# A transformer block mixing RWKV, selective attention and a gated FFN

A Trainium2 kernel in Tile, and a series of changes to it. Each change is traced through the code, then its result is given.

The kernel works on two token halves of 512: projections, an RWKV branch, attention over keys chosen by an indexer, a gated merge and a gated FFN, with float32 operands split into high and low parts for three-product matmuls. Generators in `fill` are advanced by `pump(n)`, which spends the credits that each yield names, so the work of one half is traced between the steps of another stage. The PE runs in code order under `tc.manual_schedule`, while other engines take ready work in any order that the tracked dependencies allow. `joint` computes the third FFN group for both halves with shared products, reading the scaled activations that `scaled` left in `z0` and in `d_z`. Tagged tiles share a few slots: two each for `whi` and `wlo`, three for `wst` and `acc`, four for `tmp`.

## The inputs

The reference program's inputs, by name, type and shape:

~~~text
x: float32 [1, 1024, 1024]
norm1_g: float32 [1024]
w_in: float32 [1024, 5960]
tshift_mu: float32 [1792]
w_decay_up: float32 [64, 512]
w0: float32 [512]
a_up: float32 [64, 512]
a0: float32 [512]
g_up: float32 [128, 512]
k_k: float32 [512]
k_a: float32 [512]
r_k: float32 [8, 64]
lnx_g: float32 [512]
lnx_b: float32 [512]
w_o_rwkv: float32 [512, 1024]
w_o_att: float32 [512, 1024]
w_out: float32 [1024, 1024]
norm2_g: float32 [1024]
w_ffn_in: float32 [1024, 5632]
w_ffn_out: float32 [2816, 1024]
normf_g: float32 [1024]
~~~

## The kernel

This version passes the check below. Parts that the changes do not touch are left out, as marked.

~~~python
import math
from collections import deque
from contextlib import ExitStack, nullcontext
import numpy as np
import concourse.bass as bass
import concourse.tile as tile
from concourse import mybir
from concourse._compat import with_exitstack
F32 = mybir.dt.float32
F32R = mybir.dt.float32r
BF16 = mybir.dt.bfloat16
I32 = mybir.dt.int32
I16 = mybir.dt.int16
U16 = mybir.dt.uint16
I8 = mybir.dt.int8
AF = mybir.ActivationFunctionType
ALU = mybir.AluOpType
AX = mybir.AxisListType
D = 1024
S = 1024
HT = 512
NFF = 22
GROUPS = [(0, 8), (8, 8), (16, 6)]
JOINT = 2
TOPK = 256
C1 = math.exp(-0.5)
NEG = -3.0e38
BIG = 1.0e30
CT_R, CT_K, CT_V, CT_WA, CT_GD = 0, 4, 8, 12, 13
CT_Q, CT_AK, CT_AV = 14, 18, 22
CT_IQ, CT_IK = 26, 30
CT_GA, CT_GB = 31, 39
NCT = 47
P_N1, P_N2, P_NF, P_MU, P_W0, P_A0, P_KK, P_KA, P_LG, P_LB, P_RK = 0, 8, 16, 24, 38, 42, 46, 50, 54, 58, 62
NPAR = 66
K_ID, K_ONE, K_CAUS = range(3)
@with_exitstack
def block_kernel(ctx: ExitStack, tc: tile.TileContext, ins: dict, outT: bass.AP, outR: bass.AP, stop=None, dbg=None):
    nc = tc.nc
    V, A, G, T, SY = nc.vector, nc.scalar, nc.gpsimd, nc.tensor, nc.sync
    cp = ctx.enter_context(tc.tile_pool(name="cp", bufs=1))
    wp = ctx.enter_context(tc.tile_pool(name="wp", bufs=2))
    tp = ctx.enter_context(tc.tile_pool(name="tp", bufs=4))
    dp = ctx.enter_context(tc.tile_pool(name="dp", bufs=1, space=bass.MemoryType.DRAM))
    psA = ctx.enter_context(tc.tile_pool(name="psA", bufs=3, space=bass.MemoryType.PSUM))
    psM = ctx.enter_context(tc.tile_pool(name="psM", bufs=5, space=bass.MemoryType.PSUM))
    par = cp.tile([128, NPAR], F32, name="par")
    omu = cp.tile([128, 14], F32, name="omu")
    rsk = cp.tile([128, 2, 4], F32, name="rsk")
    kc = cp.tile([128, 2, 128], F32, name="kc")
    state = cp.tile([128, 4, 64], F32, tag="S", name="S", bufs=2)
# ... lines 52 to 55 left out
    hb = cp.tile([128, 16], F32, name="hb")
# ... lines 57 to 59 left out
    mhalf = cp.tile([128, 16], F32, name="mhalf")
    V.memset(mhalf, -0.5)
    widx = cp.tile([128, 8, 8], F32, name="widx")
    halo = cp.tile([128, 14], F32, name="halo")
    smp = ctx.enter_context(tc.tile_pool(name="smp", bufs=1, side="right"))
    smp.tile([128, 48], F32, name="edge")
    def scratch(name, shape):
        return [dp.tile(shape, F32, name=f"{name}{h}") for h in range(2)]
    d_rw = {ct: dp.tile([n, 128, S], F32, name=f"d_rw{ct}")
# ... lines 69 to 77 left out
    d_z = dp.tile([8, 128, HT], F32, name="d_z")
    d_ya = scratch("d_ya", [4, 128, HT])
    d_yb = scratch("d_yb", [4, 128, HT])
    d_s = dp.tile([4, 2, HT], F32, name="d_s")
    d_bs = [dp.tile([2, 4, 256], F32, name=f"d_bs{q}") for q in range(4)]
    d_n = [dp.tile([64, 32, 32], F32, name=f"d_n{q}") for q in range(4)]
    d_w = [dp.tile([64, 32, 32], F32, name=f"d_w{q}") for q in range(4)]
    def acc():
        return psA.tile([128, HT], F32, tag="acc", name="acc")
    def mix():
        return psM.tile([128, HT], F32, tag="mix", name="mix")
    def tmp():
        return tp.tile([128, HT], F32, tag="tmp", name="tmp")
    def split(hi, lo, x):
        A.activation(hi, x, AF.Copy)
        V.tensor_tensor(lo, x, hi.bitcast(F32), op=ALU.subtract)
    wq = [SY]
    def raw_weights(src, nk=8):
        st = wp.tile([128, nk, 128], F32, tag="wst", name="wst", bufs=3)
        wq[0].dma_start(st, src)
        return st
    def weights(src, nk=8, rush=True, st=None, pool=None):
        with tc.high_priority() if rush else nullcontext():
            if st is None:
                st = raw_weights(src, nk)
            hi, lo = ((pool or wp).tile([128, nk, 128], F32R, tag=tag, name=tag, bufs=8 if pool else None)
                      for tag in ("whi", "wlo"))
            split(hi, lo, st)
        return hi, lo
# ... lines 107 to 119 left out
    def mm3_last(pss, ws, act, nk, tok=slice(0, HT), within=False):
        ahi, alo = act
        def terms(i, ks, js=range(3)):
            ps, (whi, wlo) = pss[i], ws[i]
            for j in js:
                w, a = ((whi, ahi), (wlo, ahi), (whi, alo))[j]
                for k in ks:
                    T.matmul(ps, w[:, k, :], a[:, k, tok], start=k == 0 and j == 0, stop=k == nk - 1 and j == 2)
                yield len(ks)
        n = len(pss) - within
        for i in range(n):
            yield from terms(i, range(nk - 1))
        if within:
            yield from terms(n, range(nk - 1), range(2))
        for i in range(n):
            yield from terms(i, range(nk - 1, nk))
        if within:
            yield from terms(n, range(nk - 1), (2,))
            yield from terms(n, range(nk - 1, nk))
    fill = deque()
    credit = [0]
    def pump(n):
        credit[0] += n
        while credit[0] > 0 and fill:
            try:
                credit[0] -= abs(next(fill[0]))
            except StopIteration:
                fill.popleft()
        if not fill:
            credit[0] = 0
    beside = [None]
    def ticks(n, m):
        for i in range(m):
            pump(n * (i + 1) // m - n * i // m)
            next(beside[0], None)
    def run(*gens):
        for g in gens:
            for _ in g:
                pass
    def run_over(gen):
        for n in gen:
            if n < 0:
                pump(-n)
# ... lines 163 to 179 left out
    def act_tiles(pool, tag, tags=None):
        hi, lo = ((tags or (f"{tag}hi", f"{tag}lo"))[i] for i in range(2))
        return (pool.tile([128, 8, HT], F32R, tag=hi, name=f"{tag}hi"),
                pool.tile([128, 8, HT], F32R, tag=lo, name=f"{tag}lo"))
    def opened(side, name, **kw):
        stack = ExitStack()
        return stack, stack.enter_context(tc.tile_pool(name=name, bufs=1, side=side, reuse_waits="tile", **kw))
    class Rms:
        def __init__(self, h, tok=slice(0, HT)):
            self.h, self.tok, self.n = h, tok, (tok.stop - tok.start) // 128
            self.acc = tp.tile([128, HT], F32, tag="sacc", name="sacc", bufs=2)
# ... lines 191 to 198 left out
        def columns(self, rs2=None):
            ss, n = mix(), self.n
            for t in range(n):
                T.matmul(ss[:, 2 * t:2 * t + 2], self.acc[:, t * 128:(t + 1) * 128], ones[:, 0:2],
                         start=True, stop=True)
            rs = cp.tile([128, 4], F32, tag="rs", name="rs", bufs=1)
            V.tensor_scalar(rs[:, :n], ss[:, 0:2 * n:2], 1.0 / D, 1e-6, op0=ALU.mult, op1=ALU.add)
            if rs2 is None:
                rs2 = cp.tile([128, 4], F32, tag="rs2", name="rs2", bufs=1)
            G.tensor_tensor(rs2[:, :n], rs[:, :n], mhalf[:, :n], op=ALU.pow)
            self.rs2 = rs2
# ... lines 210 to 215 left out
        def row(self):
            rb = self.spread()
            row = tp.tile([128, HT], F32, tag="sacc", name="row", bufs=2)
            A.activation(row, rb, AF.Copy)
            return row
    def gsplit(hi, lo, x, gcol):
        g = par[:, gcol:gcol + 1]
        A.activation(hi, x, AF.Copy, scale=g)
        V.scalar_tensor_tensor(lo, x, g, hi.bitcast(F32), op0=ALU.mult, op1=ALU.subtract)
    def load_x(half, h, js):
        src = ins["xT"][:, half * HT:(half + 1) * HT].rearrange("(k p) t -> p k t", p=128)
        for j in js:
            SY.dma_start(h[:, j, :], src[:, j, :])
# ... lines 229 to 236 left out
    def stage(pool, dt=F32):
        return pool.tile([128, 2, HT], dt, tag="stg", name="stg", bufs=2)
# ... lines 239 to 248 left out
    def swapped(x):
        return x.rearrange("p (n s t) -> p n s t", s=2, t=64)
# ... lines 251 to 297 left out
    def first(us, xp, pj, cp2, cs):
        hs = [xp[half].tile([128, 8, HT], F32, tag=f"h{half}", name="h") for half in range(2)]
# ... lines 300 to 306 left out
        ws = [tuple(wp.tile([128, 8, 128], F32R, tag=tag, name=tag) for tag in ("whi", "wlo")) for _ in range(2)]
        sqs, raws = [], []
        for half, h in enumerate(hs):
# ... lines 310 to 331 left out
            raw = cp2.tile([128, HT], F32, tag=f"raw{half}", name="raw")
            A.activation(raw, pss[0], AF.Copy)
            wa = cp2.tile([128, HT], F32, tag=f"wa{half}", name="wa")
# ... lines 335 to 341 left out
        def shift():
# ... lines 343 to 345 left out
            SY.dma_start(d_rw[CT_WA][0], st.rearrange("p h t -> p (h t)"))
        def rest():
            for half in range(2):
                ik = rope_one(cs, raws[half][0], half)
                kst = stage(pj, F32R)
                split(kst[0:64, 0, :], kst[0:64, 1, :], ik[0:64, :])
                for i in range(2):
                    SY.dma_start(d_ik[half].rearrange("c (p s) t -> s p c t", s=2)[i],
                                 kst[32 * i:32 * i + 32, :, :].bitcast(F32))
        return sqs, scale, rest, shift, raws
    def proj_iq(us, pj, cs, between, sqs, scale, rest, shift, raws):
        off = 256
        sqs[0].columns(rsk[:, 0, :])
# ... lines 359 to 381 left out
    def proj_v(us, pj):
        def flip(raw, half, j):
            pt = mix()
            for t in range(4):
# ... lines 386 to 422 left out
    def rwkv_consts(p):
        ind = p.tile([128, 128], F32, name="ind")[:, 0:32]
        SY.dma_start(ind, ins["ind"])
        wup = p.tile([128, 512], F32, name="wup")
        SY.dma_start(wup, ins["wa_up"])
        gup = p.tile([128, 512], F32, name="gup")
        SY.dma_start(gup, ins["g_up"])
        rmask = p.tile([128, 256], F32, name="rmask")
        SY.dma_start(rmask, ins["rmask"])
        ind16 = p.tile([16, 512], F32R, name="ind16")
# ... lines 433 to 435 left out
        for tag, n in [("wa", 256), ("gd", 256), ("x0", 1024), ("x7", 1024), ("v", 1024), ("x1", 1024), ("x2", 1024),
                       ("x4", 1024), ("x5", 1024), ("x3", 1024), ("AR", 2048), ("rhs", 512), ("UV0", 1024),
                       ("UV1", 1024), ("BK0", 1024), ("BK1", 1024), ("x6", 1024)]:
            p.tile([128, n], F32, tag=tag, name=tag)
        cmask = p.tile([128, 192], F32, name="cmask")
        SY.dma_start(cmask, ins["cmask"])
        p.tile([128, 64], F32, name="edge")
        return cmask, wup, gup, rmask, ind, ind16
    def rwkv(half, p, consts, ready=None):
        cmask, wup, gup, rmask, ind, ind16 = consts
        def t4(tag, shape=(128, 4, 256)):
            return p.tile(list(shape), F32, tag=tag, name=tag)
        for q in range(2 * half, 2 * half + 2):
            c0 = q % 2 * 256
            def load(tag, ct, n):
                t = p.tile([128, n, 256], F32, tag=tag, name=tag)
                (G if q == 0 else SY).dma_start(t, d_rw[ct][:, :, q * 256:(q + 1) * 256].rearrange("c p t -> p c t"))
                return t
# ... lines 454 to 482 left out
            P = p.tile([128, 4, 4, 65], F32, tag="P", name="P")
# ... lines 484 to 488 left out
            PC = p.tile([128, 4, 4], F32, tag="PC", name="PC")
# ... lines 490 to 499 left out
            AR = p.tile([128, 4, 4, 2, 64], F32, tag="AR", name="AR")
# ... lines 501 to 508 left out
            nq = p.tile([128, 2, 128], F32, tag="rhs", name="nq")
# ... lines 510 to 517 left out
            nr = p.tile([128, 16], F32, tag="nr", name="nr")
# ... lines 519 to 521 left out
            nr2 = p.tile([128, 2, 2, 8], F32, tag="tw", name="nr2")
# ... lines 523 to 529 left out
            nrT = p.tile([16, 256], F32R, tag="rhs", name="nrT")
# ... lines 531 to 540 left out
            UV = [p.tile([128, 2, 512], F32, tag=f"UV{i}", name="UV") for i in range(2)]
# ... lines 542 to 554 left out
            BK = [p.tile([128, 2, 2, 4, 64], F32, tag=f"BK{c}", name="BK") for c in range(2)]
# ... lines 556 to 568 left out
            bs = p.tile([128, 256], F32, tag="wa", name="bs")
# ... lines 570 to 574 left out
            MT = []
            for c in range(4):
                pr, pa = divmod(c, 2)
                m = p.tile([128, 8, 128], F32, tag=f"x{c}", name="MT")
# ... lines 579 to 596 left out
            NAT = []
            for pr in range(2):
                n = p.tile([128, 2, 512], F32, tag=f"x{4 + pr}", name="NAT")
# ... lines 600 to 607 left out
            N = p.tile([128, 32, 32], F32, tag="x6", name="N")
            for par_ in range(2):
                SY.dma_start(N[64 * par_:64 * par_ + 64], d_n[q])
            W = p.tile([128, 16, 32], F32, tag="x7", name="W")
# ... lines 612 to 614 left out
            tw = p.tile([128, 160], F32, tag="tw", name="tw")
# ... lines 616 to 623 left out
            TT = p.tile([128, 2, 8, 64], F32, tag="BK0", name="TT")
            TZ = p.tile([128, 2, 2, 8, 32], F32, tag="BK1", name="TZ")
# ... lines 626 to 652 left out
            def inner(pr):
# ... lines 654 to 658 left out
                rhs = p.tile([128, 512], F32, tag="rhs", name="rhs")
# ... lines 660 to 694 left out
            for pr in range(2):
                yb = p.tile([128, 2, 512], F32, tag=("P", "x6")[pr], name="yb")
                yc, y2 = yb[:, 0, :], yb[:, 1, :]
                for pa in range(2):
# ... lines 699 to 706 left out
                    def tiles(x, y):
                        return y.rearrange("p (c t) -> p c t", c=4)[:, x::2, :]
# ... lines 709 to 734 left out
                    new = cp.tile([128, 4, 64], F32, tag="S", name="S", bufs=2)
# ... lines 736 to 747 left out
                mn = p.tile([128, 8], F32, tag="mn", name="mn", bufs=2)
# ... lines 749 to 754 left out
                vr = p.tile([128, 8], F32, tag="vr", name="vr", bufs=2)
                V.tensor_reduce(vr, y2.rearrange("p (h t) -> p h t", h=8), axis=AX.X, op=ALU.add)
                V.tensor_scalar(vr, vr, 1.0 / 64, 64e-5, op0=ALU.mult, op1=ALU.add)
                rs = p.tile([128, 8], F32, tag="yrs", name="yrs", bufs=2)
# ... lines 759 to 766 left out
    def pieces(n):
        m = -(-n // 512)
        return [(i * (n // m), n // m) for i in range(m)]
    blocks_of = [range(4 * h, 4 * h + 4) for h in range(2)]
    LATE = [7, 6]
    def masks(bp, p):
        caus = p.tile([128, 128], F32, name="caus")
        bias, kept = {}, {}
        for b in range(8):
            n = (b + 1) * 128
            if b in LATE:
                kept[b] = bp.tile([128, n], F32, name=f"kept{b}")
                bias[b] = kept[b].bitcast(BF16)[:, 0:n]
            else:
                bias[b] = bp.tile([128, n], BF16, name=f"bias{b}")
            if b < 2:
                V.memset(bias[b], 0.0)
        bp.tile([128, 16], F32, name="edge")
        return caus, bias, kept
    def scores(keep, p, caus, kept):
        SY.dma_start(caus, ins["consts"][:, K_CAUS, :])
        ik = p.tile([128, 2, S], F32R, name="ik")
# ... lines 789 to 793 left out
        for b in range(2, 8):
            n = (b + 1) * 128
            iq = p.tile([128, 8, 128], F32R, tag="iq", name="iq", bufs=2)
# ... lines 797 to 800 left out
            s = kept[b] if b in kept else keep.tile([128, n], F32, tag=f"sc{b}", name="sc")
            for c, w in pieces(n):
                for h in range(8):
# ... lines 804 to 806 left out
                    rl = p.tile([128, 512], F32, tag="rl", name="rl", bufs=3)
# ... lines 808 to 819 left out
    def image(s, t):
        si = s.bitcast(I32)
        V.tensor_scalar(t, si, 31, 0x7fffffff, op0=ALU.arith_shift_right, op1=ALU.bitwise_and)
        V.tensor_tensor(si, si, t, op=ALU.bitwise_xor)
    def select(p, xs, order, nv, bias, junk, junka, scratch):
        nb = len(order)
        def small(tag):
            return p.tile([128, nb], F32, tag=f"{tag}{nb}", name=tag)
# ... lines 828 to 886 left out
    def attend(half, p, bias):
        blocks, nk = blocks_of[half], (half + 1) * HT
        def load(hp, behind=None):
            eng = G
            k = p.tile([128, 2, 2, nk], F32R, tag="k", name="k", bufs=2)
# ... lines 892 to 898 left out
            v = p.tile([128, nk // 128, 128], F32, tag="v", name="v", bufs=2)
# ... lines 900 to 903 left out
        def load_q(hp, part):
            q = p.tile([128, 2, 256], F32R, tag="q", name="q", bufs=2 + 2 * half)
# ... lines 906 to 909 left out
        def logits(hp, bi, e, kqv, sm):
            k, q, v = kqv
            b = blocks[bi]
            n = (b + 1) * 128
            L = p.tile([128, nk], F32, tag="L", name="L", bufs=4)
            mx = smp.tile([128, 2], F32, tag="mx", name="mx", bufs=4)
            last = -NEG
            for ci, (c, w) in enumerate(pieces(n)):
                ps = mix()
                for i in range(2):
                    T.matmul(ps[:, :w], q[bi // 2][:, e, bi % 2 * 128:bi % 2 * 128 + 128], k[:, i, e, c:c + w],
                             start=i == 0, stop=i == 1)
                V.tensor_tensor_reduce(L[:, c:c + w], ps[:, :w], bias[b][:, c:c + w], -1.0, last,
                                       ALU.add, ALU.min, mx[:, ci:ci + 1])
                last = mx[:, ci:ci + 1]
            A.activation(L[:, :n], L[:, :n], AF.Exp, scale=-1.0, bias=last, accum_out=sm[:, bi, e:e + 1])
            return L
        def turn(bi, L):
            b, pts = blocks[bi], []
            for c in range(0, b + 1, 4):
                w = min(4, b + 1 - c)
                ps = mix()
                for j in range(w):
                    T.transpose(ps[:, j * 128:(j + 1) * 128], L[:, (c + j) * 128:(c + j + 1) * 128], ident)
                pt = p.tile([128, 4, 128], F32, tag="pt", name="pt", bufs=4 + 4 * half)
                A.activation(pt[:, :w, :], ps[:, :w * 128].rearrange("p (j t) -> p j t", j=w), AF.Copy)
                pts.append(pt)
            return pts
        def values(bi, pts, kqv, py):
            b, v = blocks[bi], kqv[2]
            for j in range(b, -1, -1):
                for e in range(2):
                    T.matmul(py[64 * e:64 * e + 64, bi * 128:(bi + 1) * 128], v[:, j, 64 * e:64 * e + 64],
                             pts[e][j // 4][:, j % 4, :], start=j == b, stop=j == 0)
        def close1(sm):
            ri = smp.tile([128, 2, 4], F32, tag="ri", name="ri", bufs=2)
            V.reciprocal(ri.rearrange("p e b -> p b e"), sm)
            return ri
        def close2(ri, py, hp):
# ... lines 949 to 958 left out
            y = p.tile([128, HT], F32, tag="y", name="y")
# ... lines 960 to 969 left out
        def close4(x, hp):
            rb, y = x
            V.tensor_tensor(rb, y, rb, op=ALU.mult)
            SY.dma_start(d_yb[half][hp], rb)
        def close(closing):
            step, hp, x = closing.pop()
            if step == 2:
                closing.append((3 if half else 4, hp, close2(x, pys[hp], hp)))
            elif step == 3:
                closing.append((4, hp, close3(x, hp)))
            else:
                close4(x, hp)
        kqv, sms, pys = {}, {}, {}
        units = [(hp, bi) for hp in range(4) for bi in range(4)]
        Ls, ptss, closing = {}, {}, []
        for i in range(len(units) + 2):
            if i < len(units):
                hp, bi = units[i]
                if i == 0:
                    kqv[hp] = load(hp)
                    load_q(hp, 0)
                    load_q(hp, 1)
                if bi == 2 and hp < 3:
                    kqv[hp + 1] = load(hp + 1, sms[hp][:, 0, :] if half else None)
                    load_q(hp + 1, 0)
                    load_q(hp + 1, 1)
                if bi == 0:
                    sms[hp] = smp.tile([128, 4, 2], F32, tag="sm", name="sm", bufs=3)
                Ls[i] = []
            for e in range(2):
                if i < len(units):
                    Ls[i].append(logits(hp, bi, e, kqv[hp], sms[hp]))
                    yield 5 if half else (bi + 3) // 2
                if 0 <= i - 1 < len(units):
                    ptss.setdefault(i - 1, []).append(turn(units[i - 1][1], Ls[i - 1][e]))
                    yield 4 if half else (units[i - 1][1] + 3) // 2
            if i >= 2:
                hp2, bi2 = units[i - 2]
                if bi2 == 0:
                    pys[hp2] = mix()
                values(bi2, ptss.pop(i - 2), kqv[hp2], pys[hp2])
                if bi2 == 3:
                    ri = close1(sms[hp2])
                yield 4 if half else bi2 + 1
                if bi2 == 3:
                    closing.append((2, hp2, ri))
                elif closing:
                    close(closing)
        while closing:
            yield -6
            close(closing)
    def merge(half, zp, zs, between=None):
        yt = yhi, ylo = act_tiles(zp, "y", ("s0", "s1"))
        mt = act_tiles(zp, "m", ("s2", "s3"))
        for j in range(8):
            t = ylo[:, j, :].bitcast(F32)
            SY.dma_start(t, (d_ya if j < 4 else d_yb)[half][j % 4])
            split(yhi[:, j, :], ylo[:, j, :], t)
        yield -30
        for d in range(8):
            w = weights(ins["w_o"][d])
            ga, gb = tmp(), tmp()
            SY.dma_start(ga, d_g[half][d])
            SY.dma_start(gb, d_g[half][8 + d])
            pa = acc()
            yield from mm3(pa, w, yt, nk=4)
            V.scalar_tensor_tensor(ga, ga, 1.0, pa, op0=ALU.add, op1=ALU.mult)
            pb = acc()
            yield from mm3(pb, w, yt, nk=4, wk=4, ak=4)
            V.scalar_tensor_tensor(gb, gb, 1.0, pb, op0=ALU.add, op1=ALU.mult)
            V.tensor_tensor(ga, ga, gb, op=ALU.add)
            A.activation(mt[0][:, d, :], ga, AF.Copy, scale=0.5)
            V.scalar_tensor_tensor(mt[1][:, d, :], ga, 0.5, mt[0][:, d, :].bitcast(F32), op0=ALU.mult,
                                   op1=ALU.subtract)
        yield -10
        h = zp.tile([128, 8, HT], F32, tag="s0", name="h")
        load_x(half, h, range(8))
        sq = Rms(h)
        zt = zhi, zlo = act_tiles(zp, "z", ("s1", "s3")) if half == 0 else (None, None)
        pss = []
        if half == 0:
            pss = [acc(), acc()]
            yield from mm3_last(pss, [weights(ins["w_out"][d]) for d in range(2)], mt, 8)
        for d in range(8):
            if d == 4 and between:
                between()
            if d < len(pss):
                ps = pss[d]
            else:
                ps = acc()
                yield from mm3(ps, weights(ins["w_out"][d]), mt)
            V.tensor_tensor(h[:, d, :], h[:, d, :], ps, op=ALU.add)
            if half == 0:
                A.activation(zhi[:, d, :], h[:, d, :], AF.Copy, scale=par[:, P_N2 + d:P_N2 + d + 1])
            SY.dma_start(d_h[half][d], h[:, d, :])
            sq.add(d)
        if half == 1:
            zs.extend((h, sq))
            return
        for d in range(8):
            V.scalar_tensor_tensor(zlo[:, d, :], h[:, d, :], par[:, P_N2 + d:P_N2 + d + 1],
                                   zhi[:, d, :].bitcast(F32), op0=ALU.mult, op1=ALU.subtract)
        zs.extend((zt, sq))
    def mm3_late(pss, ws, act):
        ahi, alo = act
        for ks in (range(7), range(7, 8)):
            for ps, (whi, wlo) in zip(pss, ws):
                for w in (whi, wlo):
                    for k in ks:
                        T.matmul(ps, w[:, k, :], ahi[:, k, :], start=k == 0 and w is whi, stop=False)
                    yield len(ks)
        for ps, (whi, _) in zip(pss, ws):
            for k in range(8):
                T.matmul(ps, whi[:, k, :], alo[:, k, :], start=False, stop=k == 7)
            yield 8
    def ffn_in(f, zs, gi):
        z, sq = zs[:2]
        g0, gn = GROUPS[gi]
        for j in range(gn):
            pg, pu = acc(), acc()
            src = [ins["w_ffn_in"][2 * (g0 + j) + i] for i in range(2)]
            if gi == j == 0 and sq is not None:
                ws = [weights(x) for x in src]
                first_ = mm3_late([pg, pu], ws, z)
                for i, n in enumerate(first_):
                    yield n
                    if i == 3:
                        sq.columns()
                zs.append(sq.row())
                yield 4
            else:
                yield from mm3(pg, weights(src[0]), z)
                yield from mm3(pu, weights(src[1]), z)
            t = tmp()
            if sq is None:
                A.activation(t, pg, AF.Tanh, scale=0.5)
                V.scalar_tensor_tensor(t, t, 1.0, pg, op0=ALU.add, op1=ALU.mult)
                V.scalar_tensor_tensor(t, pu, 0.5, t, op0=ALU.mult, op1=ALU.mult)
            else:
                row, x = zs[2], tmp()
                V.tensor_tensor(x, pg, row, op=ALU.mult)
                A.activation(t, x, AF.Tanh, scale=0.5)
                V.scalar_tensor_tensor(t, t, 1.0, x, op0=ALU.add, op1=ALU.mult)
                V.scalar_tensor_tensor(x, pu, 0.5, row, op0=ALU.mult, op1=ALU.mult)
                V.tensor_tensor(t, t, x, op=ALU.mult)
            split(f[0][:, j, :], f[1][:, j, :], t)
    def ffn_out(half, zp, f, gi, sqs=None):
        gn = GROUPS[gi][1]
        final = sqs is not None
        if final:
            h = zp.tile([128, 8, HT], F32, tag="s1", name="h")
            sqs.append(Rms(h))
            for d in range(8):
                G.dma_start(h[:, d, :], d_h[half][d])
        def w(d):
            return weights(ins["w_fo1"][d] if final else ins["w_fo0"][gi, d], gn)
        pss = [acc() for _ in range(1 if final else 2)]
        yield from mm3_last(pss, [w(d) for d in range(len(pss))], f, gn, within=half == 1)
        for d in range(8):
            if final:
                t = h[:, d, :]
            else:
                t = tmp()
                SY.dma_start(t, d_h[half][d])
            if d < len(pss):
                ps = pss[d]
            else:
                ps = acc()
                yield from mm3(ps, w(d), f, nk=gn)
            V.tensor_tensor(t, t, ps, op=ALU.add)
            if final:
                sqs[0].add(d)
            else:
                SY.dma_start(d_h[half][d], t)
    def norm_out(half, sq, shared=(), stores=None):
        yield -18
        for k in shared:
            u = sq.h[:, k, sq.tok]
            A.activation(u, u, AF.Copy, scale=par[:, P_NF + k:P_NF + k + 1])
        sq.columns()
        yield -22
        rb = sq.spread()
        if shared:
            row = tmp()[:, :128 * sq.n]
            A.activation(row, rb, AF.Copy)
        for k in [*shared, *(k for k in range(8) if k not in shared)]:
            u = sq.h[:, k, sq.tok]
            if k in shared:
                G.tensor_tensor(u, u, row, op=ALU.mult)
            else:
                V.scalar_tensor_tensor(u, u, par[:, P_NF + k:P_NF + k + 1], rb, op0=ALU.mult, op1=ALU.mult)
            dst = outT[k * 128:(k + 1) * 128, half * HT + sq.tok.start:half * HT + sq.tok.stop]
            if k in shared:
                stores.append((dst, u))
            else:
                SY.dma_start(dst, u)
    def finish_out(half, zp, f):
        gn, n = GROUPS[-1][1], HT - 128
        tok, last = slice(0, n), slice(n, HT)
        h = zp.tile([128, 8, HT], F32, tag="s1", name="h")
        for d in range(8):
            G.dma_start(h[:, d, :], d_h[half][d])
        with tc.tile_pool(name="wf", bufs=1, side="left", reuse_waits="tile") as wf:
            whi, wlo = (wf.tile([128, 8, gn, 128], F32R, name=f"wf{i}") for i in range(2))
            hT, out = (wf.tile([128, D], F32, name=x) for x in ("hT", "oT"))
            grow = wf.tile([128, D], F32, name="grow")
            ss = wf.tile([128, 128], F32, name="ssT")
            G.dma_start(grow, ins["normf"].partition_broadcast(128))
            def w(d):
                with tc.high_priority():
                    split(whi[:, d], wlo[:, d], raw_weights(ins["w_fo1"][d], gn))
                return whi[:, d], wlo[:, d]
# ... lines 1182 to 1201 left out
            for g, (c, m) in enumerate(((0, 4), (4, 2), (6, 2))):
                cols = slice(c * 128, (c + m) * 128)
                ps = acc()[:, :m * 128]
                for k in range(gn):
                    for a, b in ((f[0], whi), (f[1], whi), (f[0], wlo)):
                        T.matmul(ps, a[:, k, last], b[:, c:c + m, k, :], start=k == 0 and a is f[0] and b is whi,
                                 stop=k == gn - 1 and b is wlo)
                    if g == 2 and k == 0:
                        for i in range(m):
                            T.matmul(ps[:, i * 128:(i + 1) * 128], h[:, c + i, last], ident, start=False, stop=False)
                    if (g, k) in ((0, 2), (1, 3)):
                        next(before, None)
                x, sum_ = tmp()[:, :m * 128], ss[:, g:g + 1]
                if g < 2:
                    with tc.high_priority():
                        V.tensor_tensor(hT[:, cols], hT[:, cols], ps, op=ALU.add)
                    A.activation(x, hT[:, cols], AF.Square, accum_out=sum_)
                    with tc.high_priority():
                        V.tensor_scalar(sum_, sum_, 1.0 / D, ss[:, g - 1:g] if g else 1e-6, op0=ALU.mult, op1=ALU.add)
                        V.tensor_tensor(hT[:, cols], hT[:, cols], grow[:, cols], op=ALU.mult)
            squared = A.activation(x, ps, AF.Square, accum_out=sum_)
            with tc.issue_after(squared.ins):
                for d, u in stores:
                    A.dma_start(d, u)
# ... lines 1226 to 1233 left out
    def ffn(half, zp, zs, tags, after=None):
        for gi in range(JOINT):
            f = act_tiles(zp, "f", tags)
            yield from ffn_in(f, zs, gi)
            side = iter(after() if after and gi == JOINT - 1 else ())
            for i, n in enumerate(ffn_out(half, zp, f, gi)):
                yield n
                if i % 2:
                    next(side, None)
            for _ in side:
                pass
    def scaled(z, row):
        zhi, zlo = z
        for k in range(8):
            hi, lo, t = zhi[:, k, :], zlo[:, k, :], tmp()
            V.tensor_tensor(t, hi.bitcast(F32), lo.bitcast(F32), op=ALU.add)
            V.tensor_tensor(t, t, row, op=ALU.mult)
            split(hi, lo, t)
            SY.dma_start(d_z[k], t)
            yield
    class Planes:
        def __init__(self, *aps):
            self.aps = aps
        def __getitem__(self, at):
            return self.aps[at[1]][:, at[2]]
    def parts(t):
        return [t[:, k, :] for k in range(4)], [t[:, 4 + k, :] for k in range(4)]
    def joint(z0, zp0, zs1, zp1, md):
        g0, gn = GROUPS[JOINT]
        w, X, c, f0 = ({} for _ in range(4))
        def raw(j, i):
            return raw_weights(ins["w_ffn_in"][2 * (g0 + j) + i])
        def ring(x):
            t = md.tile([128, 2, 4, 128], F32R, tag="sw", name="sw", bufs=6)
            split(t[:, 0], t[:, 1], x)
            return t[:, 0], t[:, 1]
        def first_rows(j):
            w.setdefault(j, {})["g"] = raw(j, 0)
            hi, lo = weights(None, st=w[j]["g"], rush=False)
            w[j]["a11"], w[j]["a12"] = (hi[:, 0:4], lo[:, 0:4]), (hi[:, 4:8], lo[:, 4:8])
        def s1(j):
            u = w[j]["u"] = raw(j, 1)
            s = w[j]["s"] = md.tile([128, 4, 128], F32, tag="sr", name="sr")
            V.tensor_tensor(s, u[:, 0:4], u[:, 4:8], op=ALU.add)
            w[j]["s1"] = ring(s)
        def s2(j):
            s = w[j]["s"]
            V.tensor_tensor(s, s, w[j]["g"][:, 0:4], op=ALU.subtract)
            w[j]["s2"] = ring(s)
        def s4(j):
            s = w[j]["s"]
            V.tensor_tensor(s, w[j]["g"][:, 4:8], s, op=ALU.subtract)
            w[j]["s4"] = ring(s)
        def s3(j):
            s = w[j]["s"]
            V.tensor_tensor(s, w[j]["g"][:, 0:4], w[j]["u"][:, 0:4], op=ALU.subtract)
            w[j]["s3"] = ring(s)
            w[j]["a22"] = ring(w[j]["u"][:, 4:8])
        def product(ps, weight, act, opens):
            (whi, wlo), (hi, lo) = weight, act
            for k in range(4):
                T.matmul(ps, whi[:, k, :], hi[k], start=opens and k == 0, stop=False, skip_group_check=True)
                T.matmul(ps, whi[:, k, :], lo[k], start=False, stop=False, skip_group_check=True)
            for k in range(4):
                T.matmul(ps, wlo[:, k, :], hi[k], start=False, stop=k == 3, skip_group_check=True)
        def m1(j):
            X[j] = mix()
            product(X[j], w[j]["a11"], b11, True)
            c[j] = tmp()
            A.activation(c[j], X[j], AF.Copy)
        def m2(j):
            p = mix()
            product(p, w[j]["a12"], b21, True)
            V.tensor_tensor(c[j], c[j], p, op=ALU.add)
            t = f0[j] = md.tile([128, HT], F32, tag="t0", name="t0", bufs=3)
            A.activation(t, c[j], AF.Tanh, scale=0.5)
            V.scalar_tensor_tensor(t, t, 1.0, c[j], op0=ALU.add, op1=ALU.mult)
        def ahead():
            w[0] = {"g": raw(0, 0)}
            s1(0)
            s2(0)
            s4(0)
            s3(0)
        yield ahead
        h, sq = zs1
        sq.columns()
        pump(10)
        row = sq.row()
        pump(16)
        b11, b21 = ([[x[:, k, :] for k in ks] for x in z0] for ks in (range(4), range(4, 8)))
        def normed(k):
            V.scalar_tensor_tensor(h[:, k, :], h[:, k, :], par[:, P_N2 + k:P_N2 + k + 1], row,
                                   op0=ALU.mult, op1=ALU.mult)
        def pair(pool, tag):
            t = pool.tile([128, 8, HT], F32R, tag=tag, name=tag)
            return t, parts(t)
        def old(k):
            t = tmp()
            SY.dma_start(t, d_z[k])
            return t
        t1, T1 = pair(zp1, "s2")
        for k in range(4):
            normed(k)
            x = old(k)
            V.tensor_tensor(x, h[:, k, :], x, op=ALU.subtract)
            split(t1[:, k, :], t1[:, 4 + k, :], x)
        run(*fill)
        fill.clear()
        with tc.high_priority():
            first_rows(0)
            first_rows(1)
        for j in range(2):
            m1(j)
            m2(j)
        (t2, T2), (t3, T3) = pair(zp1, "s3"), pair(zp0, "s2")
        for k in range(4):
            normed(4 + k)
            x, y = tmp(), old(k)
            V.tensor_tensor(x, h[:, 4 + k, :], h[:, k, :], op=ALU.subtract)
            V.tensor_tensor(y, y, x, op=ALU.add)
            split(t2[:, k, :], t2[:, 4 + k, :], y)
            split(t3[:, k, :], t3[:, 4 + k, :], x)
        b22, B22 = pair(zp1, "s1")
        for k in range(4):
            split(b22[:, k, :], b22[:, 4 + k, :], h[:, 4 + k, :])
        t4, T4 = pair(zp0, "s0")
        for k in range(4):
            x = old(4 + k)
            V.tensor_tensor(x, x, t2[:, k, :].bitcast(F32), op=ALU.subtract)
            V.tensor_tensor(x, x, t2[:, 4 + k, :].bitcast(F32), op=ALU.subtract)
            split(t4[:, k, :], t4[:, 4 + k, :], x)
        for j in range(gn):
            nxt, far = j + 1 < gn, j + 2 < gn
            if far:
                first_rows(j + 2)
            Y = acc()
            product(Y, w[j]["s1"], T1, True)
            m5 = tmp()
            A.activation(m5, Y, AF.Copy)
            if nxt:
                s1(j + 1)
            if far:
                m1(j + 2)
            product(X[j], w[j]["s2"], T2, False)
            u2 = md.tile([128, HT], F32, tag="u2", name="u2")
            A.activation(u2, X[j], AF.Copy)
            if nxt:
                s2(j + 1)
            product(Y, w[j]["s4"], B22, False)
            V.tensor_tensor(u2, u2, Y, op=ALU.add)
            t = tmp()
            A.activation(t, u2, AF.Tanh, scale=0.5)
            if nxt:
                s4(j + 1)
            V.scalar_tensor_tensor(t, t, 1.0, u2, op0=ALU.add, op1=ALU.mult)
            product(X[j], w[j]["s3"], T3, False)
            V.tensor_tensor(m5, X[j], m5, op=ALU.add)
            if nxt:
                s3(j + 1)
            if far:
                m2(j + 2)
            V.scalar_tensor_tensor(t, m5, 0.5, t, op0=ALU.mult, op1=ALU.mult)
            SY.dma_start(d_f[1][j], t)
            product(X[j], w[j]["a22"], T4, False)
            V.scalar_tensor_tensor(f0[j], X[j], 0.5, f0[j], op0=ALU.mult, op1=ALU.mult)
            SY.dma_start(d_f[0][j], f0[j])
        t, B12 = pair(zp1, "s2")
        for k in range(4):
            split(t[:, k, :], t[:, 4 + k, :], h[:, k, :])
        yield [Planes(*(a + b)) for a, b in zip(B12, B22)]
    def reload(half, f):
        for j in range(GROUPS[JOINT][1]):
            t = f[1][:, j, :].bitcast(F32)
            SY.dma_start(t, d_f[half][j])
            split(f[0][:, j, :], f[1][:, j, :], t)
    def chain(*gens):
        for g in gens:
            yield from g
    ctx.enter_context(tc.manual_schedule(engines={mybir.EngineType.PE}))
    su, us = [], []
    for half in (1, 0):
        st, up = opened("left", f"up{half}")
        su.append(st)
        us.insert(0, act_tiles(up, f"u{half}"))
    sb, bp = opened("right", "bp")
    sc_, cp2 = opened("right", "cs")
    caus, bias, kept = masks(bp, cp2)
    cs = cp2.tile([128, 2, S], F32, name="cs")
    sx = [opened("right", f"xp{half}") for half in range(2)]
    spj, pj = opened("left", "pj")
    run(proj_iq(us, pj, cs, proj_rwkv(us, pj, [(CT_GD, 1)]), *first(us, [p for _, p in sx], pj, cp2, cs)))
    for st, _ in reversed(sx):
        st.close()
    ss, sp = opened("right", "se")
    ss1, sp1 = opened("right", "se1")
    fill.append(chain(proj_rwkv(us, pj, [(CT_K, 4), (CT_R, 4), (CT_V, 4)]), proj_qk(us, pj, cs)))
    pump(64)
    scs = scores(sp, sp1, caus, kept)
    ss1.close()
    junkl = bp.tile([128, S], I8, name="junkl")
    with tc.tile_pool(name="se2", bufs=1, side="right", reuse_waits="tile") as sp2:
        order = [5, 2, 4, 3]
        for b in order + LATE:
            image(scs[b], sp2.tile([128, (b + 1) * 128], I32, tag="im", name="im", bufs=2))
            pump(10)
        junk = [sp2.tile([128, S], BF16, tag=f"junk{i}", name="junk") for i in range(2)]
        for y in select(sp2, [scs[b] for b in order], order, 2, bias, *junk,
                        lambda n: sp2.tile([128, S], BF16, tag="mk", name="mk", bufs=4)[:, :n]):
# ... lines 1442 to 1454 left out
    def att0():
        spj.close()
        su.pop().close()
        at0.append(opened("right", "at0"))
        gates = proj_gates(1, us[1], range(16))
        for _ in range(16):
            yield next(gates)
        yield from blend(attend(0, at0[0][1], bias), gates, 2, 2)
    fill.append(att0())
    rwkv(0, rp, consts)
    zps, z0 = [], []
    def ready():
        run(*fill)
        fill.clear()
        at0[0][0].close()
        su.pop().close()
        zps.append(opened("left", "zp0"))
        m = merge(0, zps[0][1], z0)
        next(m)
        fill.append(chain(m, ffn(0, zps[0][1], z0, ("s2", "s0"), lambda: scaled(z0[0], z0[2]))))
    rwkv(1, rp, consts, ready)
    wq[0] = SY
    sz0, zp0 = zps[0]
    sr.close()
    with tc.tile_pool(name="at1", bufs=1, side="right", reuse_waits="tile") as ap:
        pump(130)
        for n in attend(1, ap, bias):
            pump(abs(n))
    sb.close()
    (sz1, zp1), zs1, sq0 = opened("right", "zp1"), [], []
    smd, md = opened("right", "md")
    stage_j = joint(z0[0], zp0, zs1, zp1, md)
    run_over(merge(1, zp1, zs1, next(stage_j)))
    z1 = next(stage_j)
    smd.close()
    fj = act_tiles(zp0, "f", ("s2", "s0"))
    reload(0, fj)
    fill.append(ffn(1, zp1, [z1, None], ("s3", "s0")))
    pump(48)
    run_over(ffn_out(0, zp0, fj, JOINT, sq0))
    pump(60)
    run_over(norm_out(0, sq0[0]))
    pump(300)
    sz0.close()
    sfj, fp = opened("right", "fj")
    fj = tuple(fp.tile([128, GROUPS[JOINT][1], HT], F32R, name=f"fj{i}") for i in range(2))
    reload(1, fj)
    run(*fill)
    finish_out(1, zp1, fj)
    sfj.close()
    sz1.close()
# ... lines 1506 to 1513 left out
def _rope():
# ... lines 1515 to 1518 left out
    r[:, 0] = np.tile(np.cos(ang).T, (4, 1))
    r[:, 1] = np.tile(np.sin(ang).T, (4, 1))
    return r
def _layout(x, norm1_g, w_in, tshift_mu, w_decay_up, w0, a_up, a0, g_up, k_k, k_a, r_k,
            lnx_g, lnx_b, w_o_rwkv, w_o_att, w_out, norm2_g, w_ffn_in, w_ffn_out, normf_g):
    def cols(w):
        k, c = w.shape
        return np.ascontiguousarray(w.reshape(k // 128, 128, c // 128, 128).transpose(2, 1, 0, 3))
    def vec(v):
        return v.reshape(-1, 128).T
# ... lines 1529 to 1531 left out
    def halves(w):
        return w.reshape(D, 2, 4, 2, 32).transpose(0, 1, 3, 2, 4).reshape(D, 512)
# ... lines 1534 to 1548 left out
    a["rmask"] = np.tile((np.arange(256) % 64 != 0).astype(np.float32), (128, 1))
# ... lines 1550 to 1559 left out
def kernel(**inputs):
# ... lines 1561 to 1564 left out
    ins = {k: nc.dram_tensor(f"in_{k}", v.shape, mybir.dt.from_np(v.dtype), kind="ExternalInput").ap()
           for k, v in arrays.items()}
    outs = [nc.dram_tensor(n, s, F32, kind="ExternalOutput").ap()
# ... lines 1568 to 1574 left out
~~~

## The check

Each version is built for the chip and then run in the instruction-level simulator with its race detector on. The run must end, and the outputs must be finite and agree with the reference within bounds. A version can fail by a data race (a PSUM bank conflict among them), a semaphore race, a deadlock, NaN or inf, wrong values, a read of memory that it has not written, or a refusal by the build. The simulator fills memory that was never written with NaN and refuses most reads of bytes that still belong to an earlier tile. Tile gives a tile its slot at its first write; tiles of one tag take their slots in the order in which the code first writes them, while other ready work may be reordered; a deadlock over slots is found when the kernel is built.

## Change 1, to the kernel above

~~~diff
--- before.py
+++ after.py
@@ -1236,10 +1236,9 @@
             f = act_tiles(zp, "f", tags)
             yield from ffn_in(f, zs, gi)
             side = iter(after() if after and gi == JOINT - 1 else ())
-            for i, n in enumerate(ffn_out(half, zp, f, gi)):
+            for n in ffn_out(half, zp, f, gi):
                 yield n
-                if i % 2:
-                    next(side, None)
+                next(side, None)
             for _ in side:
                 pass
     def scaled(z, row):
~~~

The change advances the side generator `scaled` at every yield of `ffn_out` instead of at every second one. Two things are to be checked: whether the four slots of tag `tmp`, shared by `ffn_out`'s `t` and `scaled`'s `t`, always come free without a cycle of waits, and whether every matmul of `ffn_in` that reads the unscaled `zhi` and `zlo` precedes `scaled`'s writes to them.

`ffn_out` for half 0 and group 1 opens with `mm3_last` over two accumulators: two passes of two times three terms, 12 yields. Its first `t = tmp()` comes after them. `scaled` has eight steps, so one step per yield puts all eight inside those 12 yields, and the ninth `next(side, None)` returns the default. Each step takes one `tmp`, adds, multiplies, splits it and sends it to `d_z[k]` before its own `yield`, on V, A and SY with no matmul. So no `t` of `scaled` is held by an instruction traced later, and the `t` tiles of group 1's `ffn_out` are taken after all eight. Four slots suffice and no wait closes on itself.

`yield from ffn_in(f, zs, gi)` runs out before `side` is made, so for groups 0 and 1 every matmul on `zhi` and `zlo` is already traced. The framework orders `split(hi, lo, t)` behind those readers. The matmuls of `ffn_out` read only `f` and weight tiles, and group 2 reads `z0` in `joint` after `run(*fill)`, where the scaled values are wanted.

Verdict: it passes the check.

Result: the version passed the check.

## Change 2, to the kernel above

~~~diff
--- before.py
+++ after.py
@@ -1018,7 +1018,7 @@
         while closing:
             yield -6
             close(closing)
-    def merge(half, zp, zs, between=None):
+    def merge(half, zp, zs):
         yt = yhi, ylo = act_tiles(zp, "y", ("s0", "s1"))
         mt = act_tiles(zp, "m", ("s2", "s3"))
         for j in range(8):
@@ -1051,8 +1051,6 @@
             pss = [acc(), acc()]
             yield from mm3_last(pss, [weights(ins["w_out"][d]) for d in range(2)], mt, 8)
         for d in range(8):
-            if d == 4 and between:
-                between()
             if d < len(pss):
                 ps = pss[d]
             else:
@@ -1238,7 +1236,7 @@
             side = iter(after() if after and gi == JOINT - 1 else ())
             for i, n in enumerate(ffn_out(half, zp, f, gi)):
                 yield n
-                if i % 2:
+                if i % 3 == 2:
                     next(side, None)
             for _ in side:
                 pass
@@ -1260,7 +1258,7 @@
         return [t[:, k, :] for k in range(4)], [t[:, 4 + k, :] for k in range(4)]
     def joint(z0, zp0, zs1, zp1, md):
         g0, gn = GROUPS[JOINT]
-        w, X, c, f0 = ({} for _ in range(4))
+        h, sq = zs1
         def raw(j, i):
             return raw_weights(ins["w_ffn_in"][2 * (g0 + j) + i])
         def ring(x):
@@ -1268,7 +1266,7 @@
             split(t[:, 0], t[:, 1], x)
             return t[:, 0], t[:, 1]
         def first_rows(j):
-            w.setdefault(j, {})["g"] = raw(j, 0)
+            w[j] = {"g": raw(j, 0)}
             hi, lo = weights(None, st=w[j]["g"], rush=False)
             w[j]["a11"], w[j]["a12"] = (hi[:, 0:4], lo[:, 0:4]), (hi[:, 4:8], lo[:, 4:8])
         def s1(j):
@@ -1305,17 +1303,16 @@
             p = mix()
             product(p, w[j]["a12"], b21, True)
             V.tensor_tensor(c[j], c[j], p, op=ALU.add)
-            t = f0[j] = md.tile([128, HT], F32, tag="t0", name="t0", bufs=3)
+            t = f0[j] = md.tile([128, HT], F32, tag="t0", name="t0", bufs=2)
             A.activation(t, c[j], AF.Tanh, scale=0.5)
             V.scalar_tensor_tensor(t, t, 1.0, c[j], op0=ALU.add, op1=ALU.mult)
-        def ahead():
-            w[0] = {"g": raw(0, 0)}
-            s1(0)
-            s2(0)
-            s4(0)
-            s3(0)
-        yield ahead
-        h, sq = zs1
+        w, X, c, f0 = {}, {}, {}, {}
+        first_rows(0)
+        s1(0)
+        s2(0)
+        s4(0)
+        s3(0)
+        first_rows(1)
         sq.columns()
         pump(10)
         row = sq.row()
@@ -1337,14 +1334,9 @@
             x = old(k)
             V.tensor_tensor(x, h[:, k, :], x, op=ALU.subtract)
             split(t1[:, k, :], t1[:, 4 + k, :], x)
-        run(*fill)
-        fill.clear()
-        with tc.high_priority():
-            first_rows(0)
-            first_rows(1)
-        for j in range(2):
-            m1(j)
-            m2(j)
+        pump(30)
+        m1(0)
+        m2(0)
         (t2, T2), (t3, T3) = pair(zp1, "s3"), pair(zp0, "s2")
         for k in range(4):
             normed(4 + k)
@@ -1353,6 +1345,8 @@
             V.tensor_tensor(y, y, x, op=ALU.add)
             split(t2[:, k, :], t2[:, 4 + k, :], y)
             split(t3[:, k, :], t3[:, 4 + k, :], x)
+        run(*fill)
+        fill.clear()
         b22, B22 = pair(zp1, "s1")
         for k in range(4):
             split(b22[:, k, :], b22[:, 4 + k, :], h[:, 4 + k, :])
@@ -1363,17 +1357,14 @@
             V.tensor_tensor(x, x, t2[:, 4 + k, :].bitcast(F32), op=ALU.subtract)
             split(t4[:, k, :], t4[:, 4 + k, :], x)
         for j in range(gn):
-            nxt, far = j + 1 < gn, j + 2 < gn
-            if far:
-                first_rows(j + 2)
+            nxt = j + 1 < gn
             Y = acc()
             product(Y, w[j]["s1"], T1, True)
-            m5 = tmp()
+            m5 = md.tile([128, HT], F32, tag="m5", name="m5")
             A.activation(m5, Y, AF.Copy)
             if nxt:
                 s1(j + 1)
-            if far:
-                m1(j + 2)
+                m1(j + 1)
             product(X[j], w[j]["s2"], T2, False)
             u2 = md.tile([128, HT], F32, tag="u2", name="u2")
             A.activation(u2, X[j], AF.Copy)
@@ -1390,8 +1381,9 @@
             V.tensor_tensor(m5, X[j], m5, op=ALU.add)
             if nxt:
                 s3(j + 1)
-            if far:
-                m2(j + 2)
+                m2(j + 1)
+                if j + 2 < gn:
+                    first_rows(j + 2)
             V.scalar_tensor_tensor(t, m5, 0.5, t, op0=ALU.mult, op1=ALU.mult)
             SY.dma_start(d_f[1][j], t)
             product(X[j], w[j]["a22"], T4, False)
@@ -1400,7 +1392,7 @@
         t, B12 = pair(zp1, "s2")
         for k in range(4):
             split(t[:, k, :], t[:, 4 + k, :], h[:, k, :])
-        yield [Planes(*(a + b)) for a, b in zip(B12, B22)]
+        return [Planes(*(a + b)) for a, b in zip(B12, B22)]
     def reload(half, f):
         for j in range(GROUPS[JOINT][1]):
             t = f[1][:, j, :].bitcast(F32)
@@ -1482,10 +1474,9 @@
             pump(abs(n))
     sb.close()
     (sz1, zp1), zs1, sq0 = opened("right", "zp1"), [], []
+    run_over(merge(1, zp1, zs1))
     smd, md = opened("right", "md")
-    stage_j = joint(z0[0], zp0, zs1, zp1, md)
-    run_over(merge(1, zp1, zs1, next(stage_j)))
-    z1 = next(stage_j)
+    z1 = joint(z0[0], zp0, zs1, zp1, md)
     smd.close()
     fj = act_tiles(zp0, "f", ("s2", "s0"))
     reload(0, fj)
~~~

The change makes `joint` a plain function run after `merge(1, ...)`, prepares its first weights before the pumps, works one block ahead, finishes the fill later and slows `scaled`. Two things are to be checked: whether pumped matmuls between `first_rows(1)` and `m1(0)` can get `whi` and `wlo` slots, and whether `scaled` has updated `z0` and stored `d_z[k]` before `m1(0)` and `old(k)` read them.

Tags `whi` and `wlo` have two slots each, from `bufs=2` of `wp`. `first_rows(0)` and `first_rows(1)` take both. The readers that free them are the matmuls of `m1(0)` and `m2(0)`, then those of `m1(1)` and `m2(1)` in the loop. Ahead of `m1(0)` the code traces `pump(10)`, `pump(16)` and `pump(30)`, 56 credits of the fill, and the drain `run(*fill)` stands lower still. Each block that the fill begins calls `weights`, which is a third pair.

The PE runs in code order. The matmuls of such a block wait for the split into their `whi`. The split waits for a slot. The slot of `first_rows(0)` is freed by the last matmul of `m2(0)`, and that matmul stands on the PE behind the pumped ones. Two slots of two are held, so the circle is closed.

`scaled` now steps at every third yield, but its progress does not decide. `m1(0)` stands behind the stuck matmul and never reads `z0`. So `zhi` keeps tag `s1` of `zp0`, and the `h` of `ffn_out(0, zp0, fj, JOINT, sq0)` waits for it too.

Verdict: it deadlocks.

Result: the version deadlocked.

~~~text
DeadlockException: Deadlock detected!
Tile h_13417 (needed by I-13419, InstDMACopy from kernel.py::1121) is waiting for a slot of tag 's1' of pool 'zp0' (bufs=1); all of that tag's slots are held by zhi_7433.
Tile whi_12345 (needed by I-12347, InstActivation from kernel.py::92) is waiting for a slot of tag 'whi' (without tag= or offset=, a tile's tag is its name) of pool 'wp' (bufs=2); all of that tag's slots are held by whi_12293, whi_12321.
Tile wst_12445 (needed by I-12446, InstDMACopy from kernel.py::97) is waiting for a slot of tag 'wst' (without tag= or offset=, a tile's tag is its name) of pool 'wp' (bufs=3); all of that tag's slots are held by wst_12319, wst_12343, wst_12410.
[cut]
~~~

## Change 3, to the kernel above

~~~diff
--- before.py
+++ after.py
@@ -1018,7 +1018,7 @@
         while closing:
             yield -6
             close(closing)
-    def merge(half, zp, zs, between=None):
+    def merge(half, zp, zs):
         yt = yhi, ylo = act_tiles(zp, "y", ("s0", "s1"))
         mt = act_tiles(zp, "m", ("s2", "s3"))
         for j in range(8):
@@ -1051,8 +1051,6 @@
             pss = [acc(), acc()]
             yield from mm3_last(pss, [weights(ins["w_out"][d]) for d in range(2)], mt, 8)
         for d in range(8):
-            if d == 4 and between:
-                between()
             if d < len(pss):
                 ps = pss[d]
             else:
@@ -1260,7 +1258,7 @@
         return [t[:, k, :] for k in range(4)], [t[:, 4 + k, :] for k in range(4)]
     def joint(z0, zp0, zs1, zp1, md):
         g0, gn = GROUPS[JOINT]
-        w, X, c, f0 = ({} for _ in range(4))
+        h, sq = zs1
         def raw(j, i):
             return raw_weights(ins["w_ffn_in"][2 * (g0 + j) + i])
         def ring(x):
@@ -1268,7 +1266,7 @@
             split(t[:, 0], t[:, 1], x)
             return t[:, 0], t[:, 1]
         def first_rows(j):
-            w.setdefault(j, {})["g"] = raw(j, 0)
+            w[j] = {"g": raw(j, 0)}
             hi, lo = weights(None, st=w[j]["g"], rush=False)
             w[j]["a11"], w[j]["a12"] = (hi[:, 0:4], lo[:, 0:4]), (hi[:, 4:8], lo[:, 4:8])
         def s1(j):
@@ -1305,17 +1303,10 @@
             p = mix()
             product(p, w[j]["a12"], b21, True)
             V.tensor_tensor(c[j], c[j], p, op=ALU.add)
-            t = f0[j] = md.tile([128, HT], F32, tag="t0", name="t0", bufs=3)
+            t = f0[j] = md.tile([128, HT], F32, tag="t0", name="t0", bufs=2)
             A.activation(t, c[j], AF.Tanh, scale=0.5)
             V.scalar_tensor_tensor(t, t, 1.0, c[j], op0=ALU.add, op1=ALU.mult)
-        def ahead():
-            w[0] = {"g": raw(0, 0)}
-            s1(0)
-            s2(0)
-            s4(0)
-            s3(0)
-        yield ahead
-        h, sq = zs1
+        w, X, c, f0 = {}, {}, {}, {}
         sq.columns()
         pump(10)
         row = sq.row()
@@ -1341,10 +1332,13 @@
         fill.clear()
         with tc.high_priority():
             first_rows(0)
+            s1(0)
+            s2(0)
+            s4(0)
+            s3(0)
             first_rows(1)
-        for j in range(2):
-            m1(j)
-            m2(j)
+        m1(0)
+        m2(0)
         (t2, T2), (t3, T3) = pair(zp1, "s3"), pair(zp0, "s2")
         for k in range(4):
             normed(4 + k)
@@ -1372,8 +1366,7 @@
             A.activation(m5, Y, AF.Copy)
             if nxt:
                 s1(j + 1)
-            if far:
-                m1(j + 2)
+                m1(j + 1)
             product(X[j], w[j]["s2"], T2, False)
             u2 = md.tile([128, HT], F32, tag="u2", name="u2")
             A.activation(u2, X[j], AF.Copy)
@@ -1390,8 +1383,9 @@
             V.tensor_tensor(m5, X[j], m5, op=ALU.add)
             if nxt:
                 s3(j + 1)
-            if far:
-                m2(j + 2)
+                m2(j + 1)
+                if j + 2 < gn:
+                    first_rows(j + 2)
             V.scalar_tensor_tensor(t, m5, 0.5, t, op0=ALU.mult, op1=ALU.mult)
             SY.dma_start(d_f[1][j], t)
             product(X[j], w[j]["a22"], T4, False)
@@ -1400,7 +1394,7 @@
         t, B12 = pair(zp1, "s2")
         for k in range(4):
             split(t[:, k, :], t[:, 4 + k, :], h[:, k, :])
-        yield [Planes(*(a + b)) for a, b in zip(B12, B22)]
+        return [Planes(*(a + b)) for a, b in zip(B12, B22)]
     def reload(half, f):
         for j in range(GROUPS[JOINT][1]):
             t = f[1][:, j, :].bitcast(F32)
@@ -1482,10 +1476,9 @@
             pump(abs(n))
     sb.close()
     (sz1, zp1), zs1, sq0 = opened("right", "zp1"), [], []
+    run_over(merge(1, zp1, zs1))
     smd, md = opened("right", "md")
-    stage_j = joint(z0[0], zp0, zs1, zp1, md)
-    run_over(merge(1, zp1, zs1, next(stage_j)))
-    z1 = next(stage_j)
+    z1 = joint(z0[0], zp0, zs1, zp1, md)
     smd.close()
     fj = act_tiles(zp0, "f", ("s2", "s0"))
     reload(0, fj)
~~~

The change turns `joint` into a plain function, drops `ahead`, computes `m1` and `m2` one block ahead, and adds a second `first_rows(j + 2)` call per iteration. Two things are to be checked: whether `whi`, `wlo` and `wst` slots come free with `first_rows(j + 2)` called twice, and whether two `t0` slots suffice while `f0[j]` and `f0[j + 1]` are both live.

`run(*fill)` stands before `first_rows(0)`, so no paused block holds a weight slot. `first_rows(0)` frees its pair after `m2(0)`; `first_rows(1)` keeps the other until `m2(1)` in iteration 0. The upper `first_rows(j + 2)` takes the free slot, but the lower call rebinds `w[j + 2]` before any `m1(j + 2)`. The upper pair therefore has no matmul reader and returns once A and V have split it. The lower call follows `m2(j + 1)`, so in the loop only one pair at a time awaits matmuls still to be traced. Of three `wst` slots, `g` and `u` of block `j + 1` are held until `s3(j + 1)`, the upper call's raw tile until its split, and the lower call comes after `s3(j + 1)`. All slots come free.

`f0[j + 1]` is first written in `m2(j + 1)`, inside iteration `j`, while `f0[j]` is last read by its DMA to `d_f[0][j]` at that iteration's end. `f0[j + 2]` is written in iteration `j + 1`, and the matmuls `f0[j]` waits for precede `m2(j + 2)` on the PE. Two are live at most, which two `t0` slots hold.

Verdict: it passes the check.

Result: the version passed the check.

## Change 4, to the kernel above

~~~diff
--- before.py
+++ after.py
@@ -1010,7 +1010,7 @@
                 values(bi2, ptss.pop(i - 2), kqv[hp2], pys[hp2])
                 if bi2 == 3:
                     ri = close1(sms[hp2])
-                yield 4 if half else bi2 + 1
+                yield 3 if half else bi2 + 1
                 if bi2 == 3:
                     closing.append((2, hp2, ri))
                 elif closing:
@@ -1025,7 +1025,7 @@
             t = ylo[:, j, :].bitcast(F32)
             SY.dma_start(t, (d_ya if j < 4 else d_yb)[half][j % 4])
             split(yhi[:, j, :], ylo[:, j, :], t)
-        yield -30
+        yield (-30, -56)[half]
         for d in range(8):
             w = weights(ins["w_o"][d])
             ga, gb = tmp(), tmp()
~~~

The change lowers one yield of `attend` for the second half from 4 to 3 and raises that half's first pump in `merge` from 30 to 56. Two things are to be checked: whether the fill, paused after that pump, leaves `whi`, `wlo` and `acc` slots for `merge`'s own matmuls, and whether `scaled` has stored `d_z[0]` to `d_z[3]` before `joint`'s first `old(k)` reads.

Counted from `pump(130)`, the kernel above spends 160 + 128 + 64 + 18 = 370 credits in `attend`, reaches 530 at `merge`'s first pump and 566 at `old(0)`. It meets the check, so by 566 the fourth step of `scaled` is traced, behind the first 44 credits of `ffn_out` for group 1. At 530 the fill was thus past 8 of them. From there to 44, `w(0)` and `w(1)` hold both `whi` slots ahead of `merge`'s own matmuls on the PE, which could never start; so it stood past 44. Now `attend` gives 16 less and the pump 26 more: 540, past 54, beyond the 48 of `mm3_last`. A fill paused there holds one pair and one `acc`, or is finished. `merge` needs one pair at a time and `pa` with `pb`: two pairs, three `acc`.

`scaled` steps after yields 1, 3, 5, 7, 9 and 11 of `mm3_last`. Past it, six stores are traced, `d_z[0]` to `d_z[5]`. `old(0)` to `old(3)` are traced later, and the framework makes each read wait for its store.

Verdict: it passes the check.

Result: the version passed the check.

## Change 5, on top of change 3

~~~diff
--- before.py
+++ after.py
@@ -1236,7 +1236,7 @@
             side = iter(after() if after and gi == JOINT - 1 else ())
             for i, n in enumerate(ffn_out(half, zp, f, gi)):
                 yield n
-                if i % 2:
+                if i % 3 == 2:
                     next(side, None)
             for _ in side:
                 pass
@@ -1307,6 +1307,12 @@
             A.activation(t, c[j], AF.Tanh, scale=0.5)
             V.scalar_tensor_tensor(t, t, 1.0, c[j], op0=ALU.add, op1=ALU.mult)
         w, X, c, f0 = {}, {}, {}, {}
+        first_rows(0)
+        s1(0)
+        s2(0)
+        s4(0)
+        s3(0)
+        first_rows(1)
         sq.columns()
         pump(10)
         row = sq.row()
@@ -1347,6 +1353,8 @@
             V.tensor_tensor(y, y, x, op=ALU.add)
             split(t2[:, k, :], t2[:, 4 + k, :], y)
             split(t3[:, k, :], t3[:, 4 + k, :], x)
+        run(*fill)
+        fill.clear()
         b22, B22 = pair(zp1, "s1")
         for k in range(4):
             split(b22[:, k, :], b22[:, 4 + k, :], h[:, 4 + k, :])
@@ -1357,12 +1365,10 @@
             V.tensor_tensor(x, x, t2[:, 4 + k, :].bitcast(F32), op=ALU.subtract)
             split(t4[:, k, :], t4[:, 4 + k, :], x)
         for j in range(gn):
-            nxt, far = j + 1 < gn, j + 2 < gn
-            if far:
-                first_rows(j + 2)
+            nxt = j + 1 < gn
             Y = acc()
             product(Y, w[j]["s1"], T1, True)
-            m5 = tmp()
+            m5 = md.tile([128, HT], F32, tag="m5", name="m5")
             A.activation(m5, Y, AF.Copy)
             if nxt:
                 s1(j + 1)
~~~

The change slows `scaled`, adds an earlier copy of the first weight preparation and a second `run(*fill)`, drops one `first_rows(j + 2)` call and moves `m5` into `md`. Two things are to be checked: whether `scaled` has stored `d_z[0]` to `d_z[3]` before `old(k)` reads them, and whether the early `whi`, `wlo`, `wst` and `sw` tiles release their slots for the pumped work and the second preparation.

`scaled` steps after yields 2, 5, 8 and 11 of `ffn_out`, so `d_z[3]` needs the fill past `mm3_last`, 48 credits. The pumps match the version it starts from, which meets the check: there the fourth step, behind 44 credits, precedes `old(3)`. `merge`'s `yield -30` lies 10 + 10 + 16 = 36 credits earlier, so the fill was past 8 there. Up to 44, `w(0)` and `w(1)` would hold both `whi` slots ahead of `merge`'s matmuls on the PE, which could never start; so it was past 44. At `old(0)` it is past 80, and four stores are traced.

The second `first_rows(0)` and `first_rows(1)` rebind `w[0]` and `w[1]` before any `m1`. The early two `whi`, two `wlo`, three `wst` and five of six `sw` tiles so have no matmul reader; their last accesses are splits and subtractions on A and V. They release without the PE, one pair after another if a paused block holds the other slot. The pumped work, the drain and the second preparation then find slots. The second `run(*fill)` has nothing to run.

Verdict: it passes the check.

Result: the version passed the check.

## Change 6, on top of change 5

~~~diff
--- before.py
+++ after.py
@@ -1334,15 +1334,7 @@
             x = old(k)
             V.tensor_tensor(x, h[:, k, :], x, op=ALU.subtract)
             split(t1[:, k, :], t1[:, 4 + k, :], x)
-        run(*fill)
-        fill.clear()
-        with tc.high_priority():
-            first_rows(0)
-            s1(0)
-            s2(0)
-            s4(0)
-            s3(0)
-            first_rows(1)
+        pump(30)
         m1(0)
         m2(0)
         (t2, T2), (t3, T3) = pair(zp1, "s3"), pair(zp0, "s2")
@@ -1353,8 +1345,6 @@
             V.tensor_tensor(y, y, x, op=ALU.add)
             split(t2[:, k, :], t2[:, 4 + k, :], y)
             split(t3[:, k, :], t3[:, 4 + k, :], x)
-        run(*fill)
-        fill.clear()
         b22, B22 = pair(zp1, "s1")
         for k in range(4):
             split(b22[:, k, :], b22[:, 4 + k, :], h[:, 4 + k, :])
~~~

The change removes both `run(*fill)` calls and the second weight preparation from `joint`, putting `pump(30)` before `m1(0)`. Two things are to be checked: whether pumped matmuls between `first_rows(1)` and `m1(0)` can get `whi` and `wlo` slots, and whether the fill's `ffn` and `scaled` are complete before `m1(0)` and `old(k)` read `z0` and `d_z` and `t3` and `t4` take `s2` and `s0`.

The first preparation is now the only one. `first_rows(0)` and `first_rows(1)` hold both `whi` and both `wlo` slots, and their readers are real: `m1(0)` and `m2(0)` for the first pair, `m1(1)` and `m2(1)` for the second. Between them and `m1(0)` stand `pump(10)`, `pump(16)` and `pump(30)`, 56 credits of the work that the removed `run(*fill)` finished. Each `d` of `ffn_out` in it calls `w(d)`, a third pair.

The circle has four steps. The matmuls of the next pumped block need the split into the third `whi`. The split needs a slot. The first slot to come free is that of `first_rows(0)`, after `m2(0)`. `m2(0)` follows the pumped matmuls on the PE, which keeps code order. None of them can start.

With both drains gone, no line makes sure that `ffn` and `scaled` are complete before `m1(0)`, `old(k)`, `t3` and `t4`; that is a second risk. The first is met earlier, when the kernel is built, and `m1(0)` already stands behind the stuck matmul. `zhi` is then never released, and the `h` of `ffn_out(0, zp0, fj, JOINT, sq0)`, tag `s1` of `zp0`, waits as well.

Verdict: it deadlocks.

Result: the version deadlocked.

~~~text
DeadlockException: Deadlock detected!
Tile h_13397 (needed by I-13399, InstDMACopy from kernel.py::1121) is waiting for a slot of tag 's1' of pool 'zp0' (bufs=1); all of that tag's slots are held by zhi_7433.
Tile whi_12345 (needed by I-12347, InstActivation from kernel.py::92) is waiting for a slot of tag 'whi' (without tag= or offset=, a tile's tag is its name) of pool 'wp' (bufs=2); all of that tag's slots are held by whi_12293, whi_12321.
Tile wst_12445 (needed by I-12446, InstDMACopy from kernel.py::97) is waiting for a slot of tag 'wst' (without tag= or offset=, a tile's tag is its name) of pool 'wp' (bufs=3); all of that tag's slots are held by wst_12319, wst_12343, wst_12410.
[cut]
~~~
